# A change to a kernel

A Trainium2 kernel in raw Bass. Each change is traced through the code before it is run; then its result is given, and at the end why.

## The inputs

From the reference program:

~~~python
D_MODEL = 1024
BATCH = 1
SEQ = 1024
DEPTH = 1
DEC_BATCH = 8
DEC_SEQ = 16
PAST_LEN = 512
CHUNK = 64
RMS_EPS = 1e-6
L2_EPS = 1e-6
A_HEADS = 8
A_HEAD_DIM = 64
A_WIDTH = A_HEADS * A_HEAD_DIM
A_PREV_CHUNKS = 8
A_REACH = A_PREV_CHUNKS * CHUNK
A_BAND = A_REACH + CHUNK
MAX_REL = 128
B_HEADS = 4
B_DK = 128
B_DV = 128
B_KW = B_HEADS * B_DK
B_VW = B_HEADS * B_DV
B_CONV_CH = 2 * B_KW + B_VW
CONV_WIDTH = 4
D_FF = 4 * D_MODEL
IN_SPLIT_SIZES = (A_WIDTH, A_WIDTH, A_WIDTH, B_CONV_CH, B_VW, B_HEADS, B_HEADS, D_MODEL, D_MODEL)
IN_COLS = sum(IN_SPLIT_SIZES)
kernel_name = "hybrid_chunkband_attn_gated_deltanet_step"
_drawn_inputs = setup_inputs
def setup_inputs(seed: int = 0) -> dict:
    key = jax.random.key(seed)
    ks = jax.random.split(key, 24)
    f32 = jnp.float32
    cache_len = min(A_REACH, PAST_LEN)
    def nrm(k, shape, scale):
        return jax.random.normal(k, shape, f32) * scale
    def gain(k, shape):
        return 1.0 + 0.02 * jax.random.normal(k, shape, f32)
    return {
        'x_prompt': nrm(ks[0], (BATCH, SEQ, D_MODEL), 1.0),
        'x_sample': nrm(ks[1], (DEC_BATCH, DEC_SEQ, D_MODEL), 1.0),
        'cache_attn_k': nrm(ks[2], (DEPTH, DEC_BATCH, cache_len, A_HEADS, A_HEAD_DIM), 1.0),
        'cache_attn_v': nrm(ks[3], (DEPTH, DEC_BATCH, cache_len, A_HEADS, A_HEAD_DIM), 1.0),
        'state_conv': nrm(ks[4], (DEPTH, DEC_BATCH, CONV_WIDTH - 1, B_CONV_CH), 1.0),
        'state_delta': nrm(ks[5], (DEPTH, DEC_BATCH, B_HEADS, B_DK, B_DV), B_DK ** -0.5),
        'norm_mix_pre': gain(ks[6], (DEPTH, D_MODEL)),
        'w_in': nrm(ks[7], (DEPTH, D_MODEL, IN_COLS), D_MODEL ** -0.5),
        'rel_bias': nrm(ks[8], (DEPTH, A_HEADS, 2 * MAX_REL + 1), 0.2),
        'conv_w': nrm(ks[9], (DEPTH, CONV_WIDTH, B_CONV_CH), CONV_WIDTH ** -0.5),
        'a_log': jnp.log(jax.random.uniform(ks[10], (DEPTH, B_HEADS), f32, 1.0, 16.0)),
        'dt_bias': nrm(ks[11], (DEPTH, B_HEADS), 0.1),
        'delta_norm_w': gain(ks[12], (DEPTH, B_DV)),
        'w_proj_a': nrm(ks[13], (DEPTH, A_WIDTH, D_MODEL), A_WIDTH ** -0.5),
        'w_proj_b': nrm(ks[14], (DEPTH, B_VW, D_MODEL), B_VW ** -0.5),
        'w_out': nrm(ks[15], (DEPTH, D_MODEL, D_MODEL), D_MODEL ** -0.5),
        'norm_mix_post': gain(ks[16], (DEPTH, D_MODEL)),
        'norm_mlp_pre': gain(ks[17], (DEPTH, D_MODEL)),
        'w_up': nrm(ks[18], (DEPTH, D_MODEL, D_FF), D_MODEL ** -0.5),
        'w_down': nrm(ks[19], (DEPTH, D_FF, D_MODEL), D_FF ** -0.5),
        'norm_mlp_post': gain(ks[20], (DEPTH, D_MODEL)),
    }
def setup_inputs(seed=0):
    import zlib
    import numpy as np
    out = dict(_drawn_inputs(seed))
    spreads = {}
    factors = {'dt_bias': 3.915,
     'delta_norm_w': 37.28,
     'norm_mix_post': 10.265,
     'norm_mlp_pre': 37.399,
     'norm_mlp_post': 64.425,
     'rel_bias': 6.114,
     'cache_attn_k': 3.377}
    for name, (base, spread) in spreads.items():
        noise = np.random.default_rng([zlib.crc32(name.encode()), seed]).standard_normal(out[name].shape)
        drawn = base * np.exp(spread * noise) if base else spread * noise
        out[name] = __import__('jax').numpy.asarray(drawn.astype(out[name].dtype))
    for name, factor in factors.items():
        out[name] = (out[name] * factor).astype(out[name].dtype)
    return out
~~~

## The kernel

This version passes the check below. Parts that the changes do not touch are left out, as marked.

~~~python
import math
from contextlib import ExitStack
import concourse.bass as bass
from concourse import mybir
ALU = mybir.AluOpType
ACT = mybir.ActivationFunctionType
AX = mybir.AxisListType
F32 = mybir.dt.float32
F32R = mybir.dt.float32r
P = 128
D = 1024
DC = D // P
TP = 1024
NB, TS = 8, 16
T = TP + NB * TS
NT = T // P
NPT = TP // P
TG, NTG = 384, T // 384
# ... lines 19 to 26 left out
FF = 4 * D
# ... lines 28 to 35 left out
SLAB = 4 * DC * P
# ... lines 37 to 43 left out
def sems(env, tag, *names):
    made = [env.nc.alloc_semaphore(name=f"{tag}_{n}") for n in names]
    env.sems += made
    return made
# ... lines 48 to 50 left out
    env.sems = []
def weight_pipe(env, tag, memory):
    w = Env()
    w.raw, w.hi, w.lo = memory
    w.landed = sems(env, tag, *[f"w_landed{i}" for i in range(WRING)])
    w.hi_made, w.lo_made, w.prod = sems(env, tag, "w_hi_made", "w_lo_made", "prod")
# ... lines 57 to 63 left out
def split_hi(act, w, i, s, last=None):
# ... lines 65 to 84 left out
    squared, rooted, inv, diag_made, turned, gained, hi_made, lo_even, lo_odd, const, st_turned, st_copied, vec, gain_in = sems(
        env, "n", "squared", "rooted", "inv", "diag_made", "turned", "gained", "hi_made", "lo_even", "lo_odd",
        "const", "st_turned", "st_copied", "vec", "gain_in")
# ... lines 88 to 114 left out
        def split(act, g):
            act.wait_ge(gained, g + 1)
            act.activation(out_of(env.x_hi, g), h[:, g % HRING, :, :], ACT.Copy).then_inc(hi_made, 1)
# ... lines 118 to 272 left out
        env.proj_sent = ([(sem, 16 * count(len(ORDER), "out")) for sem in sent]
                         + [(sem, 16 * count(len(ORDER), "conv", "z")) for sem in y_sent])
        prod = w.prod
        wab, ab_land = env.wab, env.ab_land
        at = env.arena
# ... lines 278 to 301 left out
        NM, NE = 9, 10
        SKIP = S1 - S0
        sprod, sev, usum, uhi_made, ulo_made, x_dve, x_act = sems(
            env, "i", "seven_products", "seven_read", "w_sums", "w_sums_hi", "w_sums_lo", "x_sums_dve", "x_sums_act")
        at = (nc.sbuf_base + 31) // 32 * 32
        def low(name, shape):
            nonlocal at
            t, plain_ = (nc.alloc_sbuf_tensor_at(name + tag, shape, dt, offset=at)[:, :, :] for tag, dt in (("", F32R), ("_sum", F32)))
            at += 4 * math.prod(shape[1:])
            return t, plain_
        G0, G1, G2 = (slice(g * TG, (g + 1) * TG) for g in range(NTG))
        H0, H1 = slice(0, DC // 2), slice(DC // 2, DC)
# ... lines 314 to 321 left out
        X = {1: x_part["11"], 2: x_part["21"], 3: x_part["22"], 4: T_[4], 5: T_[1], 6: T_[2], 7: T_[3]}
        TSUM = {3: (x_part["22"], x_part["12"], ALU.subtract), 1: (x_part["12"], x_part["11"], ALU.subtract),
                2: (T_[3], x_part["11"], ALU.add), 4: (T_[2], x_part["21"], ALU.subtract)}
        U, U_sum = {}, {}
# ... lines 326 to 329 left out
        USUM = {7: (w11, w21, ALU.subtract), 5: (w21, w22, ALU.add), 6: (U_sum[5], w11, ALU.subtract),
                3: (w12, U_sum[6], ALU.subtract)}
        UORDER = (7, 5, 6, 3)
        PORDER = ("a", 1, 2, "b", 4, 6, 7, 5, 3)
        assert at <= nc.sbuf_usable_end
        at = env.arena + 2 * 4 * T
# ... lines 336 to 405 left out
            def x_sum_hi(k):
                act.wait_ge(x_dve, X_TOTAL[k])
                act.activation(T_[k][0], T_sum[k][1], ACT.Copy).then_inc(x_act, 1)
# ... lines 409 to 580 left out
                def m(k):
                    return bank[k][:, 0:TG]
# ... lines 583 to 686 left out
            def bank_free(i, k):
                first = {2: 1, "b": 2, 4: 3, 6: 4, 7: 5, 5: 6}
                last = {"a": 1, 1: 2, 2: 5, "b": 10}
                if k == 3:
                    pe.wait_ge(*read(i, 3))
                elif i > S0:
                    if k in last:
                        pe.wait_ge(*read(i - 1, last[k]))
                elif k in first:
                    pe.wait_ge(free, CREDIT + 6 * (S0 - 1) + first[k])
# ... lines 697 to 735 left out
    s_made, s_edge, s_read, s_part, p_made, p_scaled = sems(
        env, "a", "s_made", "s_edge", "s_read", "s_part", "p_made", "p_scaled")
# ... lines 738 to 761 left out
        late = env.c_at + 4 * CC * 256
# ... lines 763 to 794 left out
        def group(u):
            return 5 * (u // STEP) + u % STEP // 2
# ... lines 797 to 1175 left out
def stage_delta(env):
# ... lines 1177 to 1193 left out
        at = 0 if len(ns) == 4 or g + 1 == NG else 2
# ... lines 1195 to 1225 left out
        for g, mine in enumerate(GROUPS):
# ... lines 1227 to 1230 left out
        last = GROUPS[-1]
# ... lines 1232 to 1236 left out
        kind, n, s = item
# ... lines 1238 to 1251 left out
        for kind in ("grp", "prep", "scan", "heads", "fin"):
# ... lines 1253 to 1255 left out
    sem = {}
    for eng, what in (("pe", "products"), ("act", "moved"), ("dve", "combined"), ("pool", "masked")):
        for kind in ("grp", "prep", "scan", "heads", "fin"):
# ... lines 1259 to 1276 left out
    with ExitStack() as c:
        def sb(name, shape):
            return c.enter_context(nc.sbuf_tensor("d_" + name, shape, F32))
        def at(name, shape, offset):
            return nc.alloc_sbuf_tensor_at("d_" + name, shape, F32, offset=offset)
        C = [env.c0, at("c1", [P, CC, 4 * L], env.c_at + 4 * CC * 4 * L)]
# ... lines 1283 to 1292 left out
        X = [sb(f"x{i}", [P, 2, L]) for i in range(4)]
# ... lines 1294 to 1299 left out
        WU = [sb(f"wu{i}", [P, 512]) for i in range(8)]
# ... lines 1301 to 1318 left out
        B = [c.enter_context(nc.psum_tensor(f"d_B{i}", [P, 512], F32)) for i in range(8)]
# ... lines 1320 to 1560 left out
        def _(dve):
# ... lines 1562 to 1576 left out
            for item in SCHED:
# ... lines 1578 to 1580 left out
                if kind == "grp":
# ... lines 1582 to 1589 left out
                    else:
                        wait(dve, "act", *item)
                        cols = Z7[:, 256:256 + 4 * len(mine)].rearrange("p (c k q) -> p c k q", k=2, q=2)
# ... lines 1593 to 1683 left out
                else:
                    mine = GROUPS[n]
# ... lines 1686 to 1708 left out
        def _(pe):
# ... lines 1710 to 1716 left out
            for item in SCHED:
# ... lines 1718 to 1720 left out
                if kind == "grp":
                    mine = GROUPS[n]
# ... lines 1723 to 1725 left out
                    if s == "decay":
                        wait(pe, "pool", *item)
                        parts = ((0, 2, 1), (2, 4, 0)) if n == 0 else ((0, len(mine), 0),)
# ... lines 1729 to 1807 left out
                elif kind == "scan":
# ... lines 1809 to 1823 left out
                    elif s == "write":
                        wait(pe, "dve", "scan", n, "read")
                        wait(pe, "dve", "prep", n, "turn")
                        for x, p in XP:
                            dst = Z0[:, 256 + p * P:256 + p * P + P] if x else Z2[:, p * P:p * P + P]
# ... lines 1829 to 1866 left out
                else:
                    i = int(s[4])
                    mine = GROUPS[n]
# ... lines 1870 to 1874 left out
                            ins = pe.transpose(Z7[:, a:a + P], o[n % 2][:, 2 * i + cc, p, :], env.ident[:, :])
# ... lines 1876 to 1882 stand in the diff
              ("u", 1, 1)])
    for j in range(NP_):
        SLABS += [("d", j, 0), ("d", j, 1)]
        if j + 2 < NP_:
            SLABS += [("u", j + 2, 0), ("u", j + 2, 1)]
    slab = {key: n for n, key in enumerate(SLABS)}
    landing = {}
    total = [0, 0]
    for n, key in enumerate(SLABS):
# ... lines 1892 to 1902 stand in the diff
    g_in = sems(env, "t", *[f"gates_landed{i}" for i in range(G4)])
    sig, m_prod, m_free, m_scaled, m_sum, mh_made, ml_made = sems(
        env, "t", "sigmoids", "merge_products", "merge_free", "merge_scaled", "merge_sum", "merged_hi", "merged_lo")
    gain_in, gmlp_in, gout_in = sems(env, "t", "gain_landed", "gain_mlp_landed", "gain_out_landed")
    x_in = sems(env, "t", *[f"x_landed{i}" for i in range(XS)])
    r_out = sems(env, "t", *[f"resid_sent{i}" for i in range(XS)])
    o_prod, y0_made, sq0, base, sq1, root1, inv1, y_made, r_made, sq2, root2, inv2, h_made, turned, h_hi, h_lo = sems(
        env, "t", "o_products", "y0_made", "y0_squared", "y0_mean", "y1_squared", "root1", "inv1", "y_made",
# ... lines 1911 to 1916 stand in the diff
    with ExitStack() as c:
        where = env.tail_at
        def at(name, shape, dt=F32, offset=None):
            nonlocal where
            o = where if offset is None else offset
            if offset is None:
                where += (4 * math.prod(shape[1:]) + 31) // 32 * 32
            return nc.alloc_sbuf_tensor_at("t_" + name, shape, dt, offset=o)
# ... lines 1925 to 1927 left out
        xt = [at(f"x{i}", [P, D], offset=env.arena + 4 * (NT * 512 + i * D)) for i in range(XS)]
        acc = at("acc", [P, NT, D], offset=env.arena)
        HI = where
        xhi = at("act_hi", [P, DC, T], F32R)
# ... lines 1932 to 1944 stand in the diff
        tmp = [at(f"y{i}", [P, D], offset=GT + i * SLAB) for i in range(TS3)]
        W0 = where
        w0 = [[at(f"w0_{kind}{i}", [P, 2, 512], F32R, offset=W0 + (2 * i + k) * SLAB) for i in range(3)]
              for k, kind in enumerate(("hi", "lo"))]
# ... lines 1949 to 1960 stand in the diff
        hi0, lo0 = env.hi0, env.lo0
        B = [c.enter_context(nc.psum_tensor(f"t_B{i}", [P, 512], F32)) for i in range(8)]
        block = c.enter_context(nc.Block())
        def flat(t):
            return t[:, :, :].rearrange("p a b -> p (a b)")
        def made_in(key):
            if key[0] == "m":
                return ((hi0, lo0), (hi1, lo1))[key[1] % 2]
            if key[0] == "w":
                i = key[1]
                if i == 3:
                    return hi0, lo0
                return (w0[0][i], w0[1][i]) if i < 3 else (w1[0][i - 4], w1[1][i - 4])
            if key[0] == "u":
                return wm[0][key[2]], wm[1][key[2]]
            if key[1] == NP_ - 1:
                return wm[0][key[2]], wm[1][key[2]]
            return (wm[0][2], wm[1][2]) if key[2] == 0 else (hi0, lo0)
        MSTEP = [(m, g) for m in range(DC) for g in range(NTG)]
# ... lines 1980 to 1989 stand in the diff
            w_down = I["w_down"].rearrange("l (k p) n -> (l k) p n", p=P)
            w_out = I["w_out"].rearrange("l (c p) n -> p (l c) n", p=P)
            def load(n):
# ... lines 1993 to 1998 stand in the diff
                        sp.dma_start(dst[:, 4 * k:4 * k + 4, :], I[name].rearrange("l (c p) n -> p (l c) n", p=P)[
                            :, :, tile(key[1])]).then_inc(sem, 16)
                elif key[0] == "w":
                    half, i = divmod(key[1], 4)
# ... lines 2003 to 2011 stand in the diff
                    sp.wait_ge(ml_made, i - G4 + 1)
                row = (NSLAB[0] + m) * P
                for k in range(2):
                    sp.dma_start(gate[i % G4][:, k, :], env.proj[row + k * D:row + k * D + P, group(g)]
# ... lines 2016 to 2041 left out
            for n in (16, 17):
                load(n)
            for t in range(NT):
                sp.wait_ge(r_made, t + 1)
# ... lines 2046 to 2056 stand in the diff
                             ).then_inc(r_in[i], 16)
            yp = O_["y_prompt"].rearrange("a (t p) d -> (a t) p d", p=P)
# ... lines 2059 to 2062 left out
            for half in range(2):
                cols = slice(512 * half, 512 * half + 512)
                sp.wait_ge(out_dve, half + 1)
                sp.dma_start(ys[:, cols], acc[:, NT - 1, cols]).then_inc(sent, 16)
            sp.wait_ge(sent, 16 * (NT + 1))
        @block.gpsimd
        def _(pool):
            def split(n):
# ... lines 2071 to 2077 stand in the diff
                pool.tensor_tensor(ml[:, m, group(g)], gate[i % G4][:, 0, :], mh[:, m, group(g)].bitcast(F32),
                                   ALU.subtract).then_inc(ml_made, 1)
            for i in range(NM):
# ... lines 2081 to 2092 left out
            split(16)
            residual(1)
            split(17)
# ... lines 2096 to 2122 stand in the diff
                pool.tensor_tensor(acc[:, t, :], acc[:, t, :], rin[:, t, :], ALU.add).then_inc(out_pool, 1)
        @block.scalar
        def _(act):
            def split(n):
                key = SLABS[n]
                act.wait_ge(land[n % 2], landing[n]) if n > 1 else None
                if key[0] == "m" and key[1] >= 2:
                    act.wait_ge(m_prod, 3 * (key[1] - 1))
                elif key == ("w", 3):
# ... lines 2132 to 2144 stand in the diff
                    for cc in range(4):
                        act.activation(xhi[:, cc, group(0)], both[:, cc, group(0)], ACT.Copy).then_inc(act_hi, 1)
# ... lines 2147 to 2190 left out
            def first(t):
# ... lines 2192 to 2206 left out
            def h_high(t):
                act.wait_ge(turned, t + 1)
                for half in range(2):
                    act.activation(mh[:, 4 * half:4 * half + 4, tile(t)],
                                   B[1 + 2 * (t % 2) + half][:, :].rearrange("p (c m) -> p c m", m=P), ACT.Copy
                                   ).then_inc(h_hi, 1)
            for t in range(NT):
# ... lines 2214 to 2216 left out
                if t >= 2:
# ... lines 2218 to 2259 stand in the diff
                act.wait_ge(sq3, t + 1)
# ... lines 2261 to 2267 stand in the diff
            act.wait_ge(base3, 1)
            root(ss1[:, t:t + 1], rs1[:, t:t + 1], 1.0 / D, ssb[:, t:t + 1], root3)
        @block.vector
        def _(dve):
# ... lines 2272 to 2297 left out
            def first(t):
# ... lines 2299 to 2332 left out
            def finish(t):
                dve.wait_ge(root3, t + 1)
                dve.reciprocal(rs1[:, t:t + 1], rs1[:, t:t + 1]).then_inc(inv3, 1)
                dve.wait_ge(inv3, t + 1)
                if t == 0:
                    dve.wait_ge(gout_in, 16)
                dve.scalar_tensor_tensor(out=acc[:, t, :], in0=acc[:, t, :], scalar=rs1[:, t:t + 1], in1=gain3[:, :],
# ... lines 2340 to 2371 stand in the diff
            dve.wait_ge(gained3, 2)
            dve.wait_ge(r_in[2], 16)
            for half in range(2):
                cols = slice(512 * half, 512 * half + 512)
                dve.scalar_tensor_tensor(out=acc[:, NT - 1, cols], in0=tmp[0][:, cols], scalar=rs1[:, NT - 1:NT],
                                         in1=rin[:, NT - 1, cols], op0=ALU.mult, op1=ALU.add).then_inc(out_dve, 1)
        @block.tensor
        def _(pe):
            for i, (m, g) in enumerate(MSTEP):
# ... lines 2381 to 2384 left out
                h, lo = made_in(("m", m))
# ... lines 2386 to 2408 left out
            for o in range(2 * NT):
# ... lines 2410 to 2423 left out
                for cc in range(DC):
                    h, lo = (flat(x) for x in made_in(("w", 4 * half + cc // 2)))
# ... lines 2426 to 2428 left out
                        n += 1
# ... lines 2430 to 2504 stand in the diff
        env = Env()
        env.nc, env.inp, env.out, env.sems = nc, inp, out, []
        def sb(name, shape, dt=F32, c=ctx):
            return c.enter_context(nc.sbuf_tensor(name, shape, dt))
        env.ident = sb("ident", [P, P])
        env.eps = sb("eps", [P, 1])
        env.gains = sb("gains", [P, 1, DC])
        env.proj = nc.dram_tensor("proj", [sum(NSLAB) * P, T], F32).ap()
        env.resid = nc.dram_tensor("resid", [NT, P, D], F32).ap()
        env.arena = (nc.sbuf_base + 31) // 32 * 32
        env.both = sb("oa_ob", [P, DC, T])
        env.oa, env.ob = env.both[:, 0:4, :], env.both[:, 4:8, :]
        env.ob_at = env.arena + DC * T // 2 * 4
        env.tail_at = env.arena + DC * T * 4
        top = nc.sbuf_usable_end // 32 * 32 - 4 * SLAB
        env.raw = [nc.alloc_sbuf_tensor_at(f"t_raw{i}", [P, DC, P], F32, offset=top + i * SLAB) for i in range(2)]
        env.hi0, env.lo0 = (nc.alloc_sbuf_tensor_at(f"t_{kind}0", [P, DC, P], F32R, offset=top + (2 + i) * SLAB)
                            for i, kind in enumerate(("hi", "lo")))
        env.top = top
        with ExitStack() as mix:
# ... lines 2525 to 2543 left out
            with ExitStack() as qkv:
                with ExitStack() as xc:
# ... lines 2546 to 2553 left out
                    env.q, env.k, env.v = (
                        qkv.enter_context(nc.sbuf_tensor(n, [P, 4, T], F32, side="right")) for n in ("q", "k", "v"))
# ... lines 2556 to 2584 left out
~~~

## The check

Each version is built for the chip and then run in the instruction-level simulator with its race detector on. The run must end, and the outputs must be finite and agree with the reference within bounds. A version can fail by a data race, a semaphore race, a deadlock, NaN or inf, wrong values, a read of memory that it has not written, or a refusal by the build. The simulator fills memory that was never written with NaN and refuses most reads of bytes that still belong to an earlier tile. The race detector takes semaphore waits and drains, with what follows from them, as order. Queue order serves between TensorE's matmuls and transposes, except in the row-tile case below; on another engine it does not order a compute instruction's write after an earlier compute instruction's read, whatever the distance. It also counts as data races, when nothing orders them, two engines on one PSUM bank and 32-partition quadrant, reads included; two matmuls from different row tiles of one tiling mode into one bank and quadrant; and two Pool instructions in which different Q7 cores both read or both write the same 16 partitions, the cores being counted from each operand's start partition. A wait on an engine's compute instruction covers its earlier compute instructions. Most reads of SBUF or PSUM bytes last written under another tensor's name are refused, padding included.

## Change 1, to the kernel above

~~~diff
--- before.py
+++ after.py
@@ -1876,7 +1876,11 @@
                 did("pe", last if kind == "grp" else ins, item)
 def stage_tail(env):
     nc, I, O_ = env.nc, env.inp, env.out
-    NP_, ND = FF // (2 * P), 2 * NT
+    NH = FF // (2 * P)
+    NP_, ND = 2 * NH, 2 * NT
+    NT0 = TG // P
+    PORDER, UORDER = (1, 2, 4, 6, 3, 7, 5), (7, 5, 6, 3)
+    N7, NE = len(PORDER), 8
     G4, XS, TS3 = 4, 4, 3
     SLABS = ([("m", 0), ("m", 1), ("w", 0), ("m", 2), ("w", 1), ("m", 3), ("w", 2), ("m", 4), ("m", 5), ("m", 6),
               ("m", 7), ("w", 3), ("w", 4), ("w", 5), ("w", 6), ("w", 7), ("u", 0, 0), ("u", 0, 1), ("u", 1, 0),
@@ -1892,11 +1896,17 @@
         if n >= 2:
             total[n % 2] += 32 if key[0] == "m" else 16
         landing[n] = total[n % 2]
-    ups = [(0, 0, 0), (0, 0, 1), (0, 1, 0), (0, 1, 1), (0, 0, 2), (0, 1, 2)]
-    ups += [(j, a, g) for j in range(1, NP_) for a in range(2) for g in range(NTG)]
-    up_no = {key: e for e, key in enumerate(ups)}
-    def ups_done(j, a):
-        return 1 + max(up_no[j, a, g] for g in range(NTG))
+    hiddens = [(q, a, 0) for q in range(NH) for a in range(2)]
+    hiddens += [(q, a, g) for q in range(NH, NP_) for a, g in ((0, 1), (1, 2), (1, 1), (0, 2))]
+    hidden_no = {key: e for e, key in enumerate(hiddens)}
+    READ = {(0, 1): 3, (1, 2): 6, (1, 1): 7, (0, 2): 8}
+    def downs(q):
+        return range(2 * NT0) if q < NH else range(2 * NT0, ND)
+    def down_no(q, d):
+        q = min(q, NP_ - 2)
+        return 2 * NT0 * q + d if q < NH else 2 * NT0 * NH + (ND - 2 * NT0) * (q - NH) + d - 2 * NT0
+    def downs_until(q):
+        return down_no(q, downs(q)[0])
     land = sems(env, "t", "slab_landed0", "slab_landed1")
     hi_made, lo_made = sems(env, "t", "slab_hi", "slab_lo")
     act_hi, act_lo = sems(env, "t", "act_hi", "act_lo")
@@ -1911,6 +1921,8 @@
         "resid_made", "resid_squared", "root2", "inv2", "h_made", "h_turned", "h_hi", "h_lo")
     up_made, up_read, f_sq, f_hi_made, f_lo_made, down_made, added = sems(
         env, "t", "up_made", "up_read", "f_squared", "f_hi", "f_lo", "down_made", "added")
+    p_made, p_read, usum, uhi_made, ulo_made, x_dve, x_act = sems(
+        env, "t", "seven_products", "seven_read", "w_sums", "w_sums_hi", "w_sums_lo", "x_sums_dve", "x_sums_act")
     r_in = sems(env, "t", *[f"resid_landed{i}" for i in range(NTG)])
     sq3, root3, inv3, y3_made, out_pool, out_dve, sent, base3, gained3 = sems(
         env, "t", "acc_squared", "root3", "inv3", "y3_made", "out_pool", "out_dve", "sent", "last_mean", "last_gained")
@@ -1932,13 +1944,18 @@
         w1 = [[at(f"w1_{kind}{i}", [P, 2, 512], F32R, offset=HI + (2 * i + k) * SLAB) for i in range(4)]
               for k, kind in enumerate(("hi", "lo"))]
         gain1 = at("gain1", [P, D], offset=HI + 4 * DC * T - SLAB)
-        f_hi, f_lo = ([[at(f"f_{kind}{par}{a}", [P, T], F32R, offset=HI + 4 * T * (4 * par + 2 * k + a))
+        FW = T - TG
+        f_hi, f_lo = ([[at(f"f_{kind}{par}{a}", [P, FW], F32R, offset=HI + 4 * FW * (4 * par + 2 * k + a))
                         for a in range(2)] for par in range(2)] for k, kind in enumerate(("hi", "lo")))
+        t2, t2_sum = ([at(f"t2_{kind}{tag}", [P, DC // 2, TG], dt, offset=HI + 32 * FW + 2 * DC * TG * k)[:, :, :]
+                       for k, kind in enumerate(("hi", "lo"))] for tag, dt in (("", F32R), ("_sum", F32)))
         MH = where
         mh = at("merged_hi", [P, DC, T], F32R)
+        mh_sum = at("merged_hi_sum", [P, DC, T], offset=MH)
         rin = at("resid_in", [P, NT, D], offset=MH)
         ML = where
         ml = at("merged_lo", [P, DC, T], F32R)
+        ml_sum = at("merged_lo_sum", [P, DC, T], offset=ML)
         gain3 = at("gain3", [P, D], offset=ML)
         GT = where
         gate = [at(f"gates{i}", [P, 2, TG]) for i in range(G4)]
@@ -1949,12 +1966,33 @@
         wm = [[at(f"wm_{kind}{i}", [P, DC, P], F32R, offset=W0 + (2 * i + k) * SLAB) for i in range(3)]
               for k, kind in enumerate(("hi", "lo"))]
         where += 6 * SLAB
+        where_hi1 = where
         hi1 = at("hi1", [P, DC, P], F32R)
         gain2 = at("gain2", [P, D], offset=where - SLAB)
         lo1 = at("lo1", [P, DC, P], F32R)
         junk = at("junk", [P, D], offset=where - SLAB)
         f = [at(f"f{i}", [P, TG]) for i in range(2)]
         stat = at("stat", [P, 6, NT])
+        U, U_sum = {}, {}
+        for i, k in enumerate(UORDER):
+            o = GT + i * SLAB if i < 3 else where_hi1
+            U[k] = [at(f"u{k}_{kind}", [P, DC // 2, P], F32R, offset=o + n * SLAB // 2)[:, :, :] for n, kind in enumerate(("hi", "lo"))]
+            U_sum[k] = at(f"u{k}_sum", [P, DC // 2, P], offset=o + SLAB // 2)[:, :, :]
+        more = [at(f"f{2 + i}", [P, TG], offset=where_hi1 + SLAB + 4 * TG * i) for i in range(2)]
+        up_sum = {(0, 1): f[0], (1, 1): f[1], (0, 2): more[0], (1, 2): more[1]}
+        H0, H1 = slice(0, DC // 2), slice(DC // 2, DC)
+        G0, G1, G2 = (slice(g * TG, (g + 1) * TG) for g in range(NTG))
+        def views(hi, lo, h, g):
+            return [x[:, h, g] for x in (hi, lo)]
+        x11, x12, x21, x22 = (views(mh, ml, h, g) for h, g in ((H0, G1), (H0, G2), (H1, G1), (H1, G2)))
+        X = {1: x11, 2: x21, 3: x22, 4: x12, 6: t2, 7: views(mh, ml, H0, G0), 5: views(mh, ml, H1, G0)}
+        X_sum = {4: views(mh_sum, ml_sum, H0, G2), 6: t2_sum, 7: views(mh_sum, ml_sum, H0, G0), 5: views(mh_sum, ml_sum, H1, G0)}
+        TSUM = {6: ((x22, x12, ALU.subtract), (None, x11, ALU.add)), 4: ((t2, x21, ALU.subtract),),
+                7: ((t2, x11, ALU.subtract),), 5: ((x22, t2, ALU.subtract),)}
+        EARLY = [(6, 0, 0), (6, 0, 1), (6, 1, 0), (6, 1, 1), (6, "sum"), (6, "lo"), (4, 0, 0), (4, 0, 1), (4, "sum"), (4, "lo")]
+        LATE = [(7, 0, 0), (7, 0, 1), (7, "sum"), (5, 0, 0), (5, 0, 1), (7, "lo"), (5, "sum"), (5, "lo")]
+        T_STEPS = EARLY + LATE
+        T_READY = {k: T_STEPS.index((k, "lo")) + 1 for k in X_sum}
         assert where <= env.top, (where, env.top)
         ss0, ssb, ss1, rs1, ss2, rs2 = (stat[:, i, :] for i in range(6))
         raw = env.raw
@@ -1980,10 +2018,21 @@
         NM = len(MSTEP)
         SPLIT_AT = {1: 2, 3: 3, 4: 4, 6: 5, 7: 6, 9: 7, 12: 8, 15: 9, 18: 10, 21: 11}
         bank_o = (B[6], B[7], B[0])
+        bank_p = {1: 5, 2: 6, 4: 7, 6: 5, 3: 4, 7: 6, 5: 5}
+        T_AT = {6: 2 + EARLY.index((6, "sum")), 4: 2 + EARLY.index((4, "sum"))}
         def group(g):
             return slice(g * TG, (g + 1) * TG)
         def tile(t):
             return slice(t * P, (t + 1) * P)
+        def up_half(key, x):
+            return x[:, H1, :] if key[0] == "u" and key[1] >= NH and key[2] else x[:, :, :]
+        def product(q, k):
+            return p_made, N7 * (q - NH) + PORDER.index(k) + 1
+        def part_read(q, e):
+            return p_read, NE * (q - NH) + e
+        def hidden_part(x, key):
+            q, a, g = key
+            return x[q % 2][a][:, 0:TG] if q < NH else x[q % 2][a][:, (g - 1) * TG:g * TG]
         @block.sync
         def _(sp):
             w_up = I["w_up"].rearrange("l (c p) n -> p (l c) n", p=P)
@@ -1993,6 +2042,8 @@
                 key = SLABS[n]
                 if n >= 3:
                     sp.wait_ge(lo_made, n - 2)
+                if key[0] == "d" and key[1] + 1 >= NH:
+                    sp.wait_ge(usum, 4 * (min(key[1] + 1, NP_ - 1) - NH + 1))
                 dst, sem = raw[n % 2], land[n % 2]
                 if key[0] == "m":
                     for k, name in enumerate(("w_proj_a", "w_proj_b")):
@@ -2003,9 +2054,9 @@
                     sp.dma_start(flat(dst).rearrange("p (c n) -> p c n", n=512),
                                  w_out[:, 2 * i:2 * i + 2, half * 512:half * 512 + 512]).then_inc(sem, 16)
                 elif key[0] == "u":
-                    sp.dma_start(dst[:, :, :], w_up[:, :, tile(2 * key[1] + key[2])]).then_inc(sem, 16)
+                    sp.dma_start(dst[:, :, :], w_up[:, :, tile(2 * (key[1] % NH) + key[2])]).then_inc(sem, 16)
                 else:
-                    sp.dma_start(flat(dst), w_down[2 * key[1] + key[2]]).then_inc(sem, 16)
+                    sp.dma_start(flat(dst), w_down[2 * (key[1] % NH) + key[2]]).then_inc(sem, 16)
             def gates(i):
                 m, g = MSTEP[i]
                 if i >= G4:
@@ -2046,11 +2097,13 @@
                 sp.dma_start(env.resid[t], xt[t % XS][:, :]).then_inc(r_out[t % XS], 16)
                 if t >= 1 and t - 1 + XS < NT:
                     load_x(t - 1 + XS)
-            for n in range(18, len(SLABS)):
+                if t in (5, 6):
+                    load(t + 13)
+            for n in range(20, len(SLABS)):
                 load(n)
             for i in range(XS):
                 sp.wait_ge(r_out[i], 16 * len(range(i, NT, XS)))
-            sp.wait_ge(up_made, len(ups))
+            sp.wait_ge(p_made, N7 * (NP_ - NH))
             sp.dma_start(gain3[:, :], I["norm_mlp_post"].to_broadcast([P, D])).then_inc(gout_in, 16)
             for i in range(NTG):
                 sp.dma_start(rin[:, 3 * i:3 * i + 3, :], env.resid[3 * i:3 * i + 3].rearrange("t p d -> p t d")
@@ -2071,7 +2124,8 @@
                 key = SLABS[n]
                 h, lo = made_in(key)
                 pool.wait_ge(hi_made, n)
-                pool.tensor_tensor(flat(lo), flat(raw[n % 2]), flat(h).bitcast(F32), ALU.subtract).then_inc(lo_made, 1)
+                pool.tensor_tensor(up_half(key, lo), up_half(key, raw[n % 2]), up_half(key, h).bitcast(F32), ALU.subtract
+                                   ).then_inc(lo_made, 1)
             def merged_low(i):
                 m, g = MSTEP[i]
                 pool.wait_ge(mh_made, i + 1)
@@ -2096,27 +2150,52 @@
             for t in range(2, NT):
                 residual(t)
             def hidden(key):
-                e = up_no[key]
-                j, a, g = key
+                e = hidden_no[key]
+                x = f[e % 2] if key[0] < NH else up_sum[key[1:]]
                 pool.wait_ge(f_hi_made, e + 1)
-                pool.tensor_tensor(f_lo[j % 2][a][:, group(g)], f[e % 2][:, :], f_hi[j % 2][a][:, group(g)].bitcast(F32),
-                                   ALU.subtract).then_inc(f_lo_made, 1)
-            for e in range(5):
-                hidden(ups[e])
-            split(slab["u", 1, 0])
-            hidden(ups[5])
-            split(slab["u", 1, 1])
-            for j in range(NP_ - 1):
+                pool.tensor_tensor(hidden_part(f_lo, key), x[:, :], hidden_part(f_hi, key).bitcast(F32), ALU.subtract
+                                   ).then_inc(f_lo_made, 1)
+            wa, wb = raw
+            USUM = {7: (wa[:, H0, :], wb[:, H0, :], ALU.subtract), 5: (wb[:, H0, :], wb[:, H1, :], ALU.add),
+                    6: (U_sum[5], wa[:, H0, :], ALU.subtract), 3: (wa[:, H1, :], U_sum[6], ALU.subtract)}
+            def w_sums(q):
+                for e, k in enumerate(UORDER):
+                    if q > NH:
+                        pool.wait_ge(*product(q - 1, k))
+                    if k in (6, 3):
+                        pool.wait_ge(usum, 4 * (q - NH) + e)
+                    one, two, op = USUM[k]
+                    pool.tensor_tensor(U_sum[k], one, two, op).then_inc(usum, 1)
+            def w_sums_lo(q):
+                for e, k in enumerate(UORDER):
+                    pool.wait_ge(uhi_made, 4 * (q - NH) + e + 1)
+                    pool.tensor_tensor(U[k][1], U_sum[k], U[k][0].bitcast(F32), ALU.subtract).then_inc(ulo_made, 1)
+            for a in range(2):
+                hidden((0, a, 0))
+                split(slab["u", 1, a])
+            for a in range(2):
+                hidden((1, a, 0))
+            for q in range(NP_ - 1):
                 for a in range(2):
-                    split(slab["d", j, a])
+                    split(slab["d", q, a])
+                if q + 1 < NH:
+                    for a in range(2):
+                        if q:
+                            hidden((q + 1, a, 0))
+                        split(slab["u", q + 2, a])
+                    if q + 2 == NH:
+                        w_sums(q + 2)
+                        w_sums_lo(q + 2)
+                    continue
                 for a in range(2):
-                    if j + 1 < NP_:
-                        for g in range(NTG):
-                            hidden((j + 1, a, g))
-                    if j + 2 < NP_:
-                        split(slab["u", j + 2, a])
-                    elif j + 2 == NP_:
-                        split(slab["d", NP_ - 1, a])
+                    split(slab["u" if q + 2 < NP_ else "d", min(q + 2, NP_ - 1), a])
+                hidden((q + 1, 0, 1))
+                if q + 2 < NP_:
+                    w_sums(q + 2)
+                for a, g in ((1, 2), (1, 1), (0, 2)):
+                    hidden((q + 1, a, g))
+                if q + 2 < NP_:
+                    w_sums_lo(q + 2)
             for t in range(NT - 1):
                 pool.wait_ge(r_in[t // 3], 16)
                 pool.wait_ge(y3_made, t + 1)
@@ -2132,13 +2211,15 @@
                     act.wait_ge(m_prod, 3 * 7)
                 elif key[0] == "w" and key[1] >= 4:
                     act.wait_ge(m_prod, NM)
+                elif key[0] == "u" and key[1] <= NH:
+                    act.wait_ge(*((up_made, 2 * key[1] - 1 + key[2]) if key[1] else (o_prod, NT)))
                 elif key[0] == "u":
-                    act.wait_ge(*((up_made, ups_done(key[1] - 1, key[2])) if key[1] else (o_prod, NT)))
+                    act.wait_ge(*product(key[1] - 1, (2, 4)[key[2]]))
                 elif key[0] == "d" and key[1] == NP_ - 1:
-                    act.wait_ge(up_made, ups_done(NP_ - 1, key[2]))
+                    act.wait_ge(*product(key[1], (2, 4)[key[2]]))
                 elif key[0] == "d" and key[1]:
-                    act.wait_ge(down_made, ND * key[1])
-                act.activation(flat(made_in(key)[0]), flat(raw[n % 2]), ACT.Copy).then_inc(hi_made, 1)
+                    act.wait_ge(down_made, downs_until(key[1]))
+                act.activation(up_half(key, made_in(key)[0]), up_half(key, raw[n % 2]), ACT.Copy).then_inc(hi_made, 1)
             def piece(n):
                 g, k = divmod(n, 2)
                 if n == 0:
@@ -2218,42 +2299,64 @@
                     h_high(t - 2)
             second(NT - 1)
             def hidden(key):
-                e = up_no[key]
-                j, a, g = key
-                x = f[e % 2]
-                act.wait_ge(up_made, e + 1)
-                if e >= 2:
-                    act.wait_ge(f_lo_made, e - 1)
-                act.activation(x[:, :], B[5 + e % 3][:, 0:TG], ACT.Relu).then_inc(up_read, 1)
+                e = hidden_no[key]
+                if key[0] < NH:
+                    src, x = B[5 + e % 3][:, 0:TG], f[e % 2]
+                    act.wait_ge(up_made, e + 1)
+                    if e >= 2:
+                        act.wait_ge(f_lo_made, e - 1)
+                else:
+                    x = up_sum[key[1:]]
+                    src = x[:, :]
+                    act.wait_ge(*part_read(key[0], READ[key[1:]]))
+                act.activation(x[:, :], src, ACT.Relu).then_inc(up_read, 1)
                 act.wait_ge(up_read, e + 1)
                 act.activation(x[:, :], x[:, :], ACT.Square).then_inc(f_sq, 1)
                 act.wait_ge(f_sq, e + 1)
-                act.activation(f_hi[j % 2][a][:, group(g)], x[:, :], ACT.Copy).then_inc(f_hi_made, 1)
-            hidden(ups[0])
+                act.activation(hidden_part(f_hi, key), x[:, :], ACT.Copy).then_inc(f_hi_made, 1)
+            def x_sum_hi(k):
+                act.wait_ge(x_dve, T_STEPS.index((k, "sum")) + 1)
+                act.activation(X[k][0], X_sum[k][1], ACT.Copy).then_inc(x_act, 1)
+            def w_sums_hi(q):
+                for e, k in enumerate(UORDER):
+                    act.wait_ge(usum, 4 * (q - NH) + e + 1)
+                    act.activation(U[k][0], U_sum[k], ACT.Copy).then_inc(uhi_made, 1)
+            hidden((0, 0, 0))
+            split(slab["u", 1, 0])
             h_high(NT - 2)
-            hidden(ups[1])
-            hidden(ups[2])
+            hidden((0, 1, 0))
+            split(slab["u", 1, 1])
+            hidden((1, 0, 0))
             h_high(NT - 1)
-            hidden(ups[3])
-            hidden(ups[4])
-            split(slab["u", 1, 0])
-            hidden(ups[5])
-            split(slab["u", 1, 1])
-            for j in range(NP_ - 1):
+            hidden((1, 1, 0))
+            for q in range(NP_ - 1):
                 for a in range(2):
-                    split(slab["d", j, a])
+                    split(slab["d", q, a])
+                if q + 1 < NH:
+                    for a in range(2):
+                        if q:
+                            hidden((q + 1, a, 0))
+                        split(slab["u", q + 2, a])
+                    if q == T_AT[6] + 1:
+                        x_sum_hi(6)
+                    if q == T_AT[4] + 1:
+                        x_sum_hi(4)
+                    if q + 2 == NH:
+                        w_sums_hi(q + 2)
+                        x_sum_hi(7)
+                        x_sum_hi(5)
+                    continue
                 for a in range(2):
-                    if j + 1 < NP_:
-                        for g in range(NTG):
-                            hidden((j + 1, a, g))
-                    if j + 2 < NP_:
-                        split(slab["u", j + 2, a])
-                    elif j + 2 == NP_:
-                        split(slab["d", NP_ - 1, a])
+                    split(slab["u" if q + 2 < NP_ else "d", min(q + 2, NP_ - 1), a])
+                for a, g in ((0, 1), (1, 2), (1, 1), (0, 2)):
+                    hidden((q + 1, a, g))
+                if q + 2 < NP_:
+                    w_sums_hi(q + 2)
             for t in range(NT - 1):
-                act.wait_ge(added, ND * (NP_ - 2) + 2 * t + 2)
+                act.wait_ge(added, down_no(NP_ - 2, 2 * t + 1) + 1 if t >= NT0 else downs_until(NH))
                 if t == 0:
                     act.wait_ge(sq2, NT)
+                    act.wait_ge(f_lo_made, len(hiddens))
                 else:
                     act.wait_ge(sq3, t)
                 square(acc[:, t, :], D, ss0[:, t:t + 1], sq3)
@@ -2261,7 +2364,7 @@
                 root(ss0[:, t:t + 1], rs1[:, t:t + 1], 1.0 / D, env.eps[:, 0:1], root3)
             t = NT - 1
             for half, total in enumerate((ss0, ss1)):
-                act.wait_ge(added, ND * (NP_ - 2) + 2 * t + half + 1)
+                act.wait_ge(added, down_no(NP_ - 2, 2 * t + half) + 1)
                 act.wait_ge(sq3, t + half)
                 square(acc[:, t, 512 * half:512 * half + 512], 512, total[:, t:t + 1], sq3)
             act.wait_ge(sq3, NT + 1)
@@ -2340,32 +2443,90 @@
                                          op0=ALU.mult, op1=ALU.mult).then_inc(y3_made, 1)
             def last_gained(half):
                 cols = slice(512 * half, 512 * half + 512)
-                dve.wait_ge(added, ND * (NP_ - 1) - 1 + half)
+                dve.wait_ge(added, down_no(NP_ - 2, ND - 2 + half) + 1)
                 dve.tensor_tensor(tmp[0][:, cols], acc[:, NT - 1, cols], gain3[:, cols], ALU.mult).then_inc(gained3, 1)
-            for j in range(NP_ - 1):
-                if j == 0:
+            steps = 0
+            def x_step(k, *what):
+                nonlocal steps
+                hi, lo = X_sum[k]
+                if steps:
+                    dve.wait_ge(x_dve, steps)
+                if what == ("sum",):
+                    ins = dve.tensor_tensor(lo, hi, lo, ALU.add)
+                elif what == ("lo",):
+                    dve.wait_ge(x_act, (6, 4, 7, 5).index(k) + 1)
+                    ins = dve.tensor_tensor(X[k][1], lo, X[k][0].bitcast(F32), ALU.subtract)
+                else:
+                    term, n = what
+                    one, two, op = TSUM[k][term]
+                    first_ = X_sum[k][n] if one is None else one[n].bitcast(F32)
+                    ins = dve.tensor_tensor(X_sum[k][n], first_, two[n].bitcast(F32), op)
+                ins.then_inc(x_dve, 1)
+                steps += 1
+            def parts(q):
+                def m(k):
+                    return B[bank_p[k]][:, 0:TG]
+                c11, c12, c21, c22 = (up_sum[a, g][:, :] for a in range(2) for g in (1, 2))
+                dve.wait_ge(f_lo_made, hidden_no[q, 0, 1])
+                dve.wait_ge(*product(q, 1))
+                dve.tensor_copy(c11, m(1)).then_inc(p_read, 1)
+                dve.wait_ge(*product(q, 6))
+                dve.wait_ge(*part_read(q, 1))
+                dve.tensor_tensor(c12, c11, m(6), ALU.add).then_inc(p_read, 1)
+                dve.wait_ge(*part_read(q, 2))
+                dve.tensor_tensor(c11, c11, m(2), ALU.add).then_inc(p_read, 1)
+                dve.wait_ge(*product(q, 7))
+                dve.tensor_tensor(c21, c12, m(7), ALU.add).then_inc(p_read, 1)
+                dve.wait_ge(*part_read(q, 4))
+                dve.tensor_tensor(c12, c12, m(3), ALU.add).then_inc(p_read, 1)
+                dve.wait_ge(*product(q, 5))
+                dve.tensor_tensor(c22, c21, m(5), ALU.add).then_inc(p_read, 1)
+                dve.wait_ge(*part_read(q, 6))
+                dve.tensor_tensor(c21, c21, m(4), ALU.subtract).then_inc(p_read, 1)
+                dve.tensor_tensor(c12, c12, m(5), ALU.add).then_inc(p_read, 1)
+            early, late = list(EARLY), list(LATE)
+            for q in range(NP_ - 1):
+                if q == 0:
                     for i in range(XS):
                         dve.wait_ge(r_out[i], 16 * len(range(i, NT, XS)))
                     dve.wait_ge(h_made, NT)
                     dve.wait_ge(sq2, NT)
-                else:
-                    dve.wait_ge(added, ND * j)
-                for d in range(ND):
+                if q + 1 >= NH:
+                    parts(q + 1)
+                if q:
+                    dve.wait_ge(added, downs_until(q))
+                if q == 2:
+                    dve.wait_ge(h_hi, 2 * NT)
+                    dve.wait_ge(h_lo, 2 * NT)
+                    dve.wait_ge(y_made, 2 * NT)
+                    dve.wait_ge(o_prod, 2 * NT)
+                if q == NH - 2:
+                    dve.wait_ge(up_made, 2 * NH)
+                for d in downs(q):
                     t, half = divmod(d, 2)
+                    e = down_no(q, d)
                     a = acc[:, t, 512 * half:512 * half + 512]
-                    dve.wait_ge(down_made, ND * j + d + 1)
-                    if j == 0:
-                        dve.tensor_copy(a, B[(ND * j + d) % 4][:, :]).then_inc(added, 1)
+                    dve.wait_ge(down_made, e + 1)
+                    if q in (0, NH):
+                        dve.tensor_copy(a, B[e % 4][:, :]).then_inc(added, 1)
                     else:
-                        dve.tensor_tensor(a, a, B[(ND * j + d) % 4][:, :], ALU.add).then_inc(added, 1)
-                    if j == NP_ - 2 and half == 0 and t:
-                        finish(t - 1)
-                    if j == NP_ - 2 and t == NT - 1:
+                        dve.tensor_tensor(a, a, B[e % 4][:, :], ALU.add).then_inc(added, 1)
+                    if q == NH - 2 and late:
+                        x_step(*late.pop(0))
+                    if q == NP_ - 2 and half == 0:
+                        for done in {3: (0, 1), 4: (2, 3)}.get(t, (t - 1,)):
+                            finish(done)
+                    if q == NP_ - 2 and t == NT - 1:
                         last_gained(half)
                         if half == 0:
                             dve.wait_ge(sq3, NT)
                             dve.tensor_scalar(ssb[:, t:t + 1], ss0[:, t:t + 1], 1.0 / D, EPS, ALU.mult, ALU.add
                                               ).then_inc(base3, 1)
+                if 2 <= q < NH - 2 and early:
+                    x_step(*early.pop(0))
+                if q == NH - 2:
+                    while late:
+                        x_step(*late.pop(0))
             dve.wait_ge(root3, NT)
             dve.reciprocal(rs1[:, NT - 1:NT], rs1[:, NT - 1:NT]).then_inc(inv3, 1)
             dve.wait_ge(inv3, NT)
@@ -2430,75 +2591,102 @@
                 last.then_inc(o_prod, 1)
                 if half and t >= 2:
                     turn(t - 2)
-            def up(key):
-                e = up_no[key]
-                j, a, g = key
-                if j == 0:
-                    pe.wait_ge(lo_made, slab["u", 0, a])
-                    if a == 0:
-                        pe.wait_ge(h_lo, 6 * g + 6)
-                    if e in (1, 2):
-                        pe.wait_ge(y_made, 2 * (5 + e) + 1)
-                elif g == 0:
-                    pe.wait_ge(lo_made, slab["u", j, a])
+            def up(q, a):
+                e = 2 * q + a
+                pe.wait_ge(lo_made, slab["u", q, a])
+                if q == a == 0:
+                    pe.wait_ge(h_lo, 2 * NT0)
+                if e in (1, 2):
+                    pe.wait_ge(y_made, 2 * (5 + e) + 1)
                 if e >= 3:
                     pe.wait_ge(up_read, e - 2)
                 n = 0
                 for cc in range(DC):
                     for p_, q_ in ((wm[1][a], mh), (wm[0][a], ml), (wm[0][a], mh)):
-                        last = pe.matmul(B[5 + e % 3][:, 0:TG], p_[:, cc, :], q_[:, cc, group(g)],
+                        last = pe.matmul(B[5 + e % 3][:, 0:TG], p_[:, cc, :], q_[:, cc, G0],
                                          start=n == 0, stop=n == 3 * DC - 1)
                         n += 1
                 last.then_inc(up_made, 1)
-            def row_pair(i, d, first, last):
+            def up_parts(q):
+                if q == NH:
+                    pe.wait_ge(up_read, 2 * NH)
+                else:
+                    pe.wait_ge(*part_read(q - 1, NE))
+                for k in PORDER:
+                    if k in (1, 4):
+                        pe.wait_ge(lo_made, slab["u", q, 0 if k == 1 else 1])
+                    if k in UORDER:
+                        pe.wait_ge(ulo_made, 4 * (q - NH) + UORDER.index(k) + 1)
+                    if k in T_READY and q == NH:
+                        pe.wait_ge(x_dve, T_READY[k])
+                    if k in (6, 7, 5):
+                        pe.wait_ge(*part_read(q, {6: 1, 7: 3, 5: 2}[k]))
+                    if k in UORDER:
+                        w_hi, w_lo = U[k]
+                    else:
+                        w_hi, w_lo = (wm[x][k == 4][:, H0 if k == 1 else H1, :] for x in range(2))
+                    n = 0
+                    for cc in range(DC // 2):
+                        for p_, q_ in ((w_lo, X[k][0]), (w_hi, X[k][1]), (w_hi, X[k][0])):
+                            last = pe.matmul(B[bank_p[k]][:, 0:TG], p_[:, cc, :], q_[:, cc, :],
+                                             start=n == 0, stop=n == 3 * DC // 2 - 1)
+                            n += 1
+                    last.then_inc(p_made, 1)
+            def row_pair(q, d, first, last):
                 t, half = divmod(d, 2)
                 cols = slice(512 * half, 512 * half + 512)
+                mine = tile(t if q < NH else t - NT0)
                 n = 0
                 for a in range(2):
-                    h, lo = (flat(x) for x in made_in(("d", i, a)))
-                    for p_, q_ in ((f_lo[i % 2][a], h), (f_hi[i % 2][a], lo), (f_hi[i % 2][a], h)):
-                        done = pe.matmul(B[(ND * min(i, NP_ - 2) + d) % 4][:, :], p_[:, tile(t)], q_[:, cols],
+                    h, lo = (flat(x) for x in made_in(("d", q, a)))
+                    for p_, q_ in ((f_lo[q % 2][a], h), (f_hi[q % 2][a], lo), (f_hi[q % 2][a], h)):
+                        done = pe.matmul(B[down_no(q, d) % 4][:, :], p_[:, mine], q_[:, cols],
                                          start=first and n == 0, stop=last and n == 5)
                         n += 1
                 return done
-            def bank_free(j, d):
-                if ND * j + d >= 4:
-                    pe.wait_ge(added, ND * j + d - 3)
-            def down(j):
-                pe.wait_ge(lo_made, slab["d", j, 1])
-                pe.wait_ge(f_lo_made, 6 * j + 6)
-                for d in range(ND):
-                    if j == 0 and d == 0:
+            def bank_free(q, d):
+                if down_no(q, d) >= 4:
+                    pe.wait_ge(added, down_no(q, d) - 3)
+            def made(q):
+                return len([key for key in hiddens if key[0] <= q])
+            def down(q):
+                pe.wait_ge(lo_made, slab["d", q, 1])
+                pe.wait_ge(f_lo_made, made(q))
+                for d in downs(q):
+                    if q == 0 and d == 0:
                         pe.wait_ge(h_lo, 2 * NT)
                         pe.wait_ge(y_made, 2 * NT)
-                    bank_free(j, d)
-                    row_pair(j, d, True, True).then_inc(down_made, 1)
+                    bank_free(q, d)
+                    row_pair(q, d, True, True).then_inc(down_made, 1)
             def down_last():
-                j = NP_ - 2
-                pe.wait_ge(lo_made, slab["d", j, 1])
-                for d in range(4):
-                    bank_free(j, d)
-                    row_pair(j, d, True, False)
-                pe.wait_ge(lo_made, slab["d", j + 1, 1])
-                pe.wait_ge(f_lo_made, 6 * NP_)
-                for d in range(ND):
-                    if d >= 4:
-                        bank_free(j, d)
-                        row_pair(j, d, True, False)
-                    row_pair(j + 1, d, False, True).then_inc(down_made, 1)
-            up(ups[0])
+                q = NP_ - 2
+                ds = downs(q)
+                pe.wait_ge(lo_made, slab["d", q, 1])
+                pe.wait_ge(f_lo_made, made(q))
+                for d in ds[:4]:
+                    bank_free(q, d)
+                    row_pair(q, d, True, False)
+                pe.wait_ge(lo_made, slab["d", q + 1, 1])
+                pe.wait_ge(f_lo_made, made(q + 1))
+                for i, d in enumerate(ds):
+                    if i >= 4:
+                        bank_free(q, d)
+                        row_pair(q, d, True, False)
+                    row_pair(q + 1, d, False, True).then_inc(down_made, 1)
+            up(0, 0)
             turn(NT - 2)
-            up(ups[1])
-            up(ups[2])
+            up(0, 1)
+            up(1, 0)
             turn(NT - 1)
-            for e in range(3, 6):
-                up(ups[e])
-            for j in range(NP_ - 1):
-                for a in range(2):
-                    for g in range(NTG):
-                        up((j + 1, a, g))
-                if j < NP_ - 2:
-                    down(j)
+            up(1, 1)
+            for q in range(NP_ - 1):
+                if q + 1 >= NH:
+                    up_parts(q + 1)
+                elif q:
+                    for a in range(2):
+                        up(q + 1, a)
+                if q < NP_ - 2:
+                    down(q)
             down_last()
 def build(nc, inp, out):
     with ExitStack() as ctx:
~~~

### Trace

1. Hunks in order.
   - Constants: NH=16, NP_=32, NT0=3, PORDER, UORDER, N7=7, NE=8.
   - Numbering: `hiddens`, `READ`, `downs`, `down_no`.
   - Seven new semaphores.
   - Layout: f_hi/f_lo narrowed to 768 columns; t2, mh_sum, ml_sum, U, U_sum, `more`, X views and T steps added.
   - bank_p and helper functions.
   - sync: `usum` wait before d loads, u loads 18 and 19 moved earlier, p_made wait before gain3.
   - Pool: half splits, hidden, w_sums, w_sums_lo.
   - ACT: split waits, hidden, x_sum_hi, w_sums_hi, final squares.
   - DVE: x_step, parts, downs per token group.
   - PE: up, up_parts, down, down_last.

2. Space. FW=768. f_hi/f_lo take 8·4·768 = 24576 bytes, and t2 takes 2·6144 = 12288. The sum, 36864, equals 4·DC·T, the size of HI. The three U pairs at GT need 3·4096 = 12288, the size of the gates (4·2·384·4). U[3] lies in hi1. `more` takes 3072 of lo1's 4096 bytes. `where` does not grow, so the assert is unaffected.

3. Does the algebra hold? Let A11=wa[H0], A12=wa[H1], A21=wb[H0], A22=wb[H1].
   - Weight sums: 7 is A11−A21, 5 is A21+A22, 6 is that minus A11, 3 is A12 minus sum 6.
   - Token sums: 6 is x22−x12+x11, 4 is that minus x21, 7 is t2−x11 = x22−x12, 5 is x22−t2 = x12−x11.
   - `parts` forms c11=m1+m2, c12=m1+m6+m3+m5, c21=m1+m6+m7−m4, c22=m1+m6+m7+m5.

   This is the Winograd form, so values agree.

4. Slab ring. u(q) sits at 18+4(q−1)+a for q≥1, d(q) at 20+4q+a (d31 at 142 and 143), so a selects raw[a]. Could d(15) overwrite raw while the sums of u(16) read it? `usum` is awaited at 4·(16−16+1)=4, all four sums. For d(30) and d(31) it is 64. Closed. wm: u(q) for q from 1 to 16 waits up_made 2q−1+a, the product that read wm[a]. Later ones wait products 2 and 4, the last readers of wm[0] and wm[1].

5. PSUM. bank_p is 1→5, 2→6, 4→7, 6→5, 3→4, 7→6, 5→5.
   - Product 6 waits part_read 1 (m1 copied), 7 waits 3 (m2 read), 5 waits 2 (m6 read).
   - Products of the next q wait part_read 8. The first q=16 waits up_read 32.
   - DVE's m2 is covered by the wait on product 6, m4 and m3 by those on 6 and 7.
   - Downs use banks 0 to 3 with `added` at e−3.

   Each DVE op has at most one PSUM input. No conflict.

6. DVE `parts`, same-engine writes after reads. c11 is rewritten after `part_read(q, 2)`, which covers the read by part 2. c12 is rewritten after part 4, and c21 after part 6. The final c12 write follows the wait on 6, which covers part 5. The first write awaits `hidden_no[q, 0, 1]`, 32 at q=16, so the earlier Pool reads are done. Closed.

7. x steps. EARLY runs at q=2..11: sum 6 falls at q=6 with ACT at q==7, and sum 4 at q=10 with ACT at q==11. The matching "lo" steps come at q=7 and q=11. LATE starts with down 0 of q=14, after up_made 32, so mh's G0 is free. `dve.wait_ge(x_dve, steps)` orders every step after the one before. Reads of sum bytes use the names that wrote them: "_sum" is written and read by DVE and ACT, then mh/ml/t2 is rewritten before PE reads. PE waits T_READY 6, 10, 16, 18. Closed.

8. Deadlock at q=14? PE does up(15,a) before down(14). ACT then splits u16 (up_made 31, 32), runs w_sums_hi and x_sum_hi(7). DVE's (7,"lo") at the sixth down waits x_act 3 and blocks nothing ACT needs. Start: up(1,0) waits lo_made 18, split after up_made 1. No cycle appears.

9. f buffers: hidden(q) writes f_hi[q%2] after split d(q−1), which waits down_made through q−2. junk shares lo1 with `more`, but the final squares wait f_lo_made for all hiddens. gain3 and rin follow p_made 112. Closed.

10. Pool weight sums. U_sum[k] is at `offset=o + SLAB // 2`, and U[k][1] (n=1) is at the same offset: the same 2048 bytes. `w_sums` issues, for q=16:
    - sum 7 (usum 1);
    - sum 5 (usum 2);
    - wait usum 2, sum 6 reads U_sum[5] (usum 3);
    - wait usum 3, sum 3 reads U_sum[6] (usum 4).

    `w_sums_lo` then writes U[7][1] after uhi_made 1, U[5][1] after 2, U[6][1] after 3, U[3][1] after 4.

11. Is sum 6's read of U_sum[5] finished before U[5][1] overwrites it? Pool itself waited usum 3 before sum 3, so yes.

12. Is sum 3's read of U_sum[6] finished before U[6][1] overwrites it? The write is guarded by `pool.wait_ge(uhi_made, 4 * (q - NH) + e + 1)` with e=2, that is 3. ACT's third increment follows `act.wait_ge(usum, 4 * (q - NH) + e + 1)`, also 3. Sum 3 gives usum 4, which neither wait includes. Pool has issued only the U[7] and U[5] low parts in between, and it waits on neither of them.

13. Another route to usum 4? Sync's d(15) load waits usum 4, but ACT's split of d(15) comes in iteration 15, after w_sums_hi(16). PE waits only ulo_made. For q≥17 the hiddens between w_sums(q+2) and its low parts wait f_hi_made, which derives from p_read and products of q+1, not from usum of q+2. No route exists. The Trainium skill's GPSIMD page says completion does not hold back the next Pool instruction; each core moves on alone. The check's detector does not take queue order for a write after an earlier read on this engine, at any distance. The pair is unordered on every trip, q=16 to 31.

14. Weighing. Values, banks, waits and space otherwise close. The remaining fault is the Pool overwrite of U_sum[6] by U[6][1] with sum 3's read unordered. It is certain by structure and first met at q=16. Forecast: the detector reports a data race in SBUF there.

Verdict before the run: it fails with a data race (chance of passing: 20 in 100).

### Result

The version passed the check. It also gave the right result on a Trainium2 chip.

## Why change 1 passed

A near version deadlocked:

~~~text
DeadlockException: Deadlock detected!
simulate(): machine quiescent with 47 timeline(s) still parked — deadlock:
  core 0 I-13303: parked on SemWait { wait: SyncWait { sync_type: semaphore, id: 103, ant_name: Some("t_slab_lo"), wait_mode: sem_ge_imm, wait_value: Some(86), wait_reg: None }, receive_overhead_ns: 0 }
  core 0 I-13826: parked on SemWait { wait: SyncWait { sync_type: semaphore, id: 102, ant_name: Some("t_slab_hi"), wait_mode: sem_ge_imm, wait_value: Some(86), wait_reg: None }, receive_overhead_ns: 35 }
[cut]
~~~

From that version to this one:

~~~diff
--- before.py
+++ after.py
@@ -1881,5 +1881,5 @@
     NT0 = TG // P
     PORDER, UORDER = (1, 2, 4, 6, 3, 7, 5), (7, 5, 6, 3)
-    NM, NE = len(PORDER), 8
+    N7, NE = len(PORDER), 8
     G4, XS, TS3 = 4, 4, 3
     SLABS = ([("m", 0), ("m", 1), ("w", 0), ("m", 2), ("w", 1), ("m", 3), ("w", 2), ("m", 4), ("m", 5), ("m", 6),
@@ -2028,5 +2028,5 @@
             return x[:, H1, :] if key[0] == "u" and key[1] >= NH and key[2] else x[:, :, :]
         def product(q, k):
-            return p_made, NM * (q - NH) + PORDER.index(k) + 1
+            return p_made, N7 * (q - NH) + PORDER.index(k) + 1
         def part_read(q, e):
             return p_read, NE * (q - NH) + e
@@ -2104,5 +2104,5 @@
             for i in range(XS):
                 sp.wait_ge(r_out[i], 16 * len(range(i, NT, XS)))
-            sp.wait_ge(p_made, NM * (NP_ - NH))
+            sp.wait_ge(p_made, N7 * (NP_ - NH))
             sp.dma_start(gain3[:, :], I["norm_mlp_post"].to_broadcast([P, D])).then_inc(gout_in, 16)
             for i in range(NTG):
~~~

The easiest place to break was a name. `N7, NE = len(PORDER), 8` gives 7, while further down the same function `NM = len(MSTEP)` gives 24 (8 times 3). The near version called the first one `NM` too. `product` runs only after both assignments, so there it returned 24 per step.

For q=16 the factor is zero and nothing shows. For q=17 `product(17, 1)` asked for `p_made` 25 instead of 8, and `product(17, 2)` for 26 instead of 9. PE can reach only 10: `part_read(17, 1)` holds its product 6 until DVE copies m1, and DVE waits for 25. All of `p_made` ends at 112, so the final sync wait of 384 was also out of reach.

The message fits. Slab 86 is `("u", 18, 0)`. ACT splits it only after `product(17, 2)`, so `hi_made` stays below 86 and the Pool split's `pool.wait_ge(hi_made, n)` parks, likely I-13826. The `slab_lo` wait for 86 is likely the sync load of slab 88, `sp.wait_ge(lo_made, n - 2)`.

With `N7`, step q adds 7 increments and `product` counts by 7. The deciding rule comes from the code: a Python closure reads the variable's last value.

The trace in hindsight. The argument went wrong in steps 13 and 14; step 12 is true. No semaphore does order sum 3's read of `U_sum[6]` before the write of `U[6][1]`; that part was right, and the passing version still has the pair. The false step was to call it a certain race on the check's sentence alone.

Step 13 cited the GPSIMD page's warning but not its limit. The page says core k starts the next instruction when it finishes its own share, and the stale read it describes is of partitions that a different core wrote. The printed operands all span partitions from 0, so the same core reads and later writes each row. The check's wording on queue order reads more strictly than this result, and the run does not settle which rule the detector applied.

Step 8 tried only the waits at q=14 and at the start, and no step compared `N7` with `NM = len(MSTEP)` or put q=17 into `product`. In the traced version the renamed constant had already closed that risk.

To carry over. When a change adds a count used inside a nested function, look for a later assignment to that name and evaluate the wait for the second step, since the first can have a zero factor. Before citing the GPSIMD page's warning for a Pool write after a Pool read, compare the start partitions of the operands.
